# A change to a kernel

A Trainium2 kernel in raw Bass. Each change is traced through the code before it is run; then its result is given, and at the end why.

## The inputs

From the reference program:

~~~python
D_MODEL = 1024
BATCH = 1
SEQ = 512
DEPTH = 1
CHUNK = 64
Q_BLOCK = 128
POOL_WIDTH = D_MODEL // 2
POOL_WINDOWS = (2, 4, 8, 16)
N_POOL_GROUPS = len(POOL_WINDOWS)
POOL_GROUP = POOL_WIDTH // N_POOL_GROUPS
SB_HEAD_DIM = 64
SB_HEADS = (D_MODEL // 2) // SB_HEAD_DIM
SB_WIDTH = SB_HEADS * SB_HEAD_DIM
IN_WIDTH = POOL_WIDTH + 3 * SB_WIDTH
N_BRANCHES = 2
D_FF = 4 * D_MODEL
RMS_EPS = 1e-6
DEPTH_2 = 2
N_META = 16
N_A_LAYERS = DEPTH_2 // 2
N_B_LAYERS = DEPTH_2 - N_A_LAYERS
NORM_EPS = 1e-6
GDN_QK_HEADS = 8
GDN_V_HEADS = 16
GDN_DK = 128
GDN_DV = 128
GDN_CONV = 4
GDN_CHUNK = 64
GDN_QK_W = GDN_QK_HEADS * GDN_DK
GDN_V_W = GDN_V_HEADS * GDN_DV
GDN_CONV_W = 2 * GDN_QK_W + GDN_V_W
GDN_IN_W = GDN_CONV_W + GDN_V_W + 2 * GDN_V_HEADS
MLA_HEADS = 16
MLA_NOPE = 128
MLA_ROPE = 64
MLA_V = 128
MLA_Q_RANK = 256
MLA_KV_RANK = 128
MLA_QK = MLA_NOPE + MLA_ROPE
MLA_V_W = MLA_HEADS * MLA_V
MLA_IN_W = MLA_Q_RANK + MLA_V_W
ROPE_THETA = 10000.0
def setup_inputs(seed=0):
    out = dict(first_inputs(seed))
    for name, value in second_inputs(seed + 1).items():
        if name != "x":
            out[name + "_2"] = value
    return out
def setup_inputs(seed=0):
    import zlib
    import numpy as np
    out = dict(_drawn_inputs(seed))
    spreads = {}
    factors = {'pool_scale': 3.732,
     'b_gate': 8.0,
     'g_post_mix': 3.021,
     'g_pre_mlp': 3.278,
     'g_post_mlp': 3.426,
     'pre_norm_2': 2.696,
     'post_norm_2': 3.822,
     'gdn_out_norm_2': 5.064,
     'kv_norm_2': 5.725,
     'kv_latent_norm_2': 5.904,
     'mla_q_latent_norm_2': 8.0}
    for name, (base, spread) in spreads.items():
        noise = np.random.default_rng([zlib.crc32(name.encode()), seed]).standard_normal(out[name].shape)
        drawn = base * np.exp(spread * noise) if base else spread * noise
        out[name] = __import__('jax').numpy.asarray(drawn.astype(out[name].dtype))
    for name, factor in factors.items():
        out[name] = (out[name] * factor).astype(out[name].dtype)
    return out
~~~

## The kernel

This version passes the check below. Parts that the changes do not touch are left out, as marked.

~~~python
import concourse.bass as bass
import numpy as np
from concourse import mybir
from contextlib import ExitStack
F32 = mybir.dt.float32
FR = mybir.dt.float32r
BF16 = mybir.dt.bfloat16
ALU = mybir.AluOpType
ACT = mybir.ActivationFunctionType
AX = mybir.AxisListType
P = 128
D = 1024
KT = D // P
SEQ, META = 512, 16
T = META + SEQ
HALF = T // 2
PW = KT * P
RING = 4
AHEAD = 2
NG = 4
HG = 4
QUERY_TILES = (0, 2, 1, 3)
CHUNKS = 5
# ... lines 24 to 31 left out
P_GDN = P_FF + 64
P_KV = P_GDN + 64
P_MLA = P_KV + 5
# ... lines 35 to 57 left out
def two(ap):
    return ap.rearrange("p (a b) -> p a b", a=2)
def build(nc, A, out):
    ctx = ExitStack()
    with ctx:
        def sb(name, cols, dt=F32):
            return ctx.enter_context(nc.sbuf_tensor(name, [P, cols], dt))
# ... lines 65 to 68 left out
        X = sb("x_res", KT * T)[:].rearrange("p (k t) -> p k t", k=KT)
        x_home = nc.dram_tensor("x_home", (P, KT, T), F32).ap()
        mats = sb("mats", NMAT * P)[:].rearrange("p (m n) -> p m n", m=NMAT)
        cols = sb("cols", NCOL)
        conv_w = sb("conv_w", NG * 32)
        rows_ab = sb("rows_ab", 32)
        rope = sb("rope", 2 * T)[:].rearrange("p (a t) -> p a t", a=2)
        small = sb("small", 768)
        with nc.sbuf_tensor("wp_s", [P, 1024], FR) as wpt:
            wp_s = wpt[:].rearrange("p (h n) -> p h n", h=2)
        qs_f = sb("qs_f", 1024)
        with nc.sbuf_tensor("wba_s", [P, 2 * 256 + 96], FR) as wba_all:
            pass
        wba_f = sb("wba_f", 2 * 256 + 96)
        wba_s = wba_all[:, 0:512].rearrange("p (h k n) -> p h k n", h=2, k=KT)
# ... lines 84 to 91 stand in the diff
        F = sb("work", 9408)
        with nc.sbuf_tensor("y_split", [P, 2 * KT * T], FR) as yt:
            Y = yt[:].rearrange("p (h k t) -> p h k t", h=2, k=KT)
        OV = sb("ov", 2 * KT * T)
        with nc.sbuf_tensor("aux", [P, 3200], FR) as AUX:
            pass
        AX2 = sb("aux_f", 3200)
        wp_raw = small[:, 0:512]
        wba_raw = small[:, 512:768]
        krope = small[:, 0:T]
        PS = ctx.enter_context(nc.psum_tensor("ps", [P, 8, 512], F32))
        def acc2(b):
            return PS[:, b:b + 2, 0:HALF]
        def norm_scratch(t, base, n):
            v = [t[:, base + i * T:base + i * T + n] for i in range(6)]
            return dict(sq=v[0:2], sum=v[2], rs=v[3], tmp=v[4:6])
# ... lines 108 to 113 stand in the diff
        vt = vtf.rearrange("p (s c) -> p s c", s=4)
        aprob = F[:, 2048 + 8 * SEQ:2048 + 8 * SEQ + 1280]
        ABS, SPF = (ab0, ab1), (sp0, sp1)
        ge = (F[:, 8192:8704], F[:, 8704:9216])
        gate_home = [gates[:, m, :] for m in range(4)]
        gate_home += [qs_f[:, 0:SEQ], qs_f[:, SEQ:2 * SEQ], F[:, 7424:7936], AX2[:, 2560:3072]]
# ... lines 120 to 124 left out
        pa, pb, pc = (F[:, 4096 + i * (PADC + SEQ):4096 + (i + 1) * (PADC + SEQ)] for i in range(3))
# ... lines 126 to 134 left out
        accT = F[:, 0:KT * T].rearrange("p (k t) -> p k t", k=KT)
# ... lines 136 to 143 left out
        TN = [quad(OV, 2560 + 512 * c) for c in range(CHUNKS)]
        AT = [quad(OV, 5120 + 512 * c) for c in range(CHUNKS)]
        U = [quad(AX2, 512 * c) for c in range(CHUNKS)]
        S = quad(OV, 7680)
        CL = (quad(F, 8448), quad(AX2, 2560))
        QS = (quad(qs_f, 0), quad(qs_f, 512))
        C0 = QS
        VB, KD, R, VN, QD, SQO, RO = (quad(OV, 512 * i) for i in range(7))
        SD = quad(OV, 4112)
        zrow = (small[:, 0:T], wba_f[:, 0:T], F[:, 8448:8448 + T], AX2[:, 2560:2560 + T])
        zsig = OV[:, 3584:3584 + T]
# ... lines 155 to 162 stand in the diff
        al_e = OV[:, 3440:3456]
        ba_f = OV[:, 3456:3456 + T]
        spare = mats.rearrange("p m n -> p (m n)")
        PR = (spare[:, 1792:1792 + 272], OV[:, 0:T])
        PT = (OV[:, 528:912].rearrange("p (c n) -> p c n", c=3),
              OV[:, 912:1552].rearrange("p (c n) -> p c n", c=CHUNKS))
        rq = (OV[:, 528:1040], OV[:, 1040:1552])
        VT = OV[:, 1552:4112].rearrange("p (c n) -> p c n", c=CHUNKS)
        YM = yt[:, 4112:8208].rearrange("p (h k t) -> p h k t", h=2, k=4)
        mz = (qs_f[:, 0:SEQ], qs_f[:, SEQ:2 * SEQ], spare[:, 1280:1792], spare[:, 128:640])
        mzsig = wba_f[:, 0:SEQ]
        FILL = (5, 1)
        TAIL = (4, 6, 5, 1)
        sems = {}
        def sem(name):
            if name not in sems:
                sems[name] = ctx.enter_context(nc.semaphore(name))
            return sems[name]
# ... lines 181 to 183 left out
        used = sem("panel_used")
        def mat(i, n=P):
            return mats[0:n, i, 0:n]
        def col(name, i=0, n=P):
            return cols[0:n, COL[name] + i:COL[name] + i + 1]
        def turn(p, i, length):
            return p if i is None else p + i * length
        def split_high(act, p, i=None, length=0):
            s = p % RING
            rounds = 16 * (p // RING + 1)
            act.wait_ge(landed[s], rounds if i is None else rounds + i * (16 * length // RING))
            if p >= RING:
                act.wait_ge(used, turn(p - RING + 1, i, length))
            act.activation(wsp[:, s, 0, :], raw[:, s, :], ACT.Copy).then_inc(hi_ready, 1)
        def split_low(pool, p, i=None, length=0):
            s = p % RING
            pool.wait_ge(hi_ready, turn(p + 1, i, length))
            pool.tensor_tensor(wsp[:, s, 1, :], raw[:, s, :], wsp[:, s, 0, :].bitcast(F32),
                               ALU.subtract).then_inc(lo_ready, 1)
# ... lines 203 to 206 left out
        def mm3t(pe, b, wh, wl, x, k, start, stop):
            for a in range(2):
                c = slice(a * HALF, (a + 1) * HALF)
                last = mm3(pe, PS[:, b + a, 0:HALF], wh, wl, x[:, 0, k, c], x[:, 1, k, c], start, stop)
            return last
        def panel(p, kt):
            s = p % RING
            c = slice(kt * P, (kt + 1) * P)
            return wsp[:, s, 0, c], wsp[:, s, 1, c]
        def tile_512(pe, p, b, x, i=None, length=0, x_ready=None, signal=True):
            pe.wait_ge(lo_ready, turn(p + 1, i, length))
            for kt in range(KT):
                if x_ready is not None:
                    pe.wait_ge(*split_ready(x_ready, kt + 1))
                last = mm3(pe, PS[:, b, :], *panel(p, kt), x[:, 0, kt, META:T], x[:, 1, kt, META:T],
                           kt == 0, kt == KT - 1)
            last.then_inc(used, 1)
# ... lines 224 to 230 left out
        NORMS = ["n1", "nA", "n2", "nB", "n3", "nC", "n4", "nD"]
        SPLITS = ["n1", "n2", "n3", "n4", "n5"]
        ADDS = ["nA", "nB", "nC", "nD"]
        ON_PE = ["n2", "n3", "n4"]
        ON_DVE = ["n1", "nA", "nB", "nC", "nD"]
        def nth(tag, k, per=KT, among=NORMS):
            return per * among.index(tag) + k
        def split_ready(tag, k):
            return sem("norm_lo"), nth(tag, k, among=SPLITS)
        def added(tag, k):
            return sem("norm_added_pool" if k % 2 else "norm_added"), nth(tag, k // 2 + 1, KT // 2, among=ADDS)
        def squares_read(tag, k):
            if tag in ON_PE:
                return sem("norm_acc"), nth(tag, k + 1, among=ON_PE)
            return sem("norm_sum"), nth(tag, max(1, k), KT - 1, among=ON_DVE)
        def norm_square(act, tag, src, N, kt, ready=None):
            if ready is not None:
                act.wait_ge(*ready(kt))
            if kt >= 2:
                act.wait_ge(*squares_read(tag, kt - 2))
            act.activation(N["sq"][kt % 2], src(kt), ACT.Square).then_inc(sem("norm_sq"), 1)
        def norm_squares(act, tag, src, N, ready=None):
            for kt in range(KT):
                norm_square(act, tag, src, N, kt, ready)
        def norm_sum_step(dve, tag, N, kt):
            dve.wait_ge(sem("norm_sq"), nth(tag, kt + 1))
            if kt > 1:
                dve.wait_ge(*squares_read(tag, kt - 1))
            dve.tensor_tensor(N["sum"], N["sq"][0] if kt == 1 else N["sum"], N["sq"][kt % 2],
                              ALU.add).then_inc(sem("norm_sum"), 1)
        def norm_sum(dve, tag, N):
            for kt in range(1, KT):
                norm_sum_step(dve, tag, N, kt)
        def norm_mean(pe, tag, N, wide, b=4, m=MEAN_D):
            if tag in ON_PE:
                for kt in range(KT):
                    pe.wait_ge(sem("norm_sq"), nth(tag, kt + 1))
                    for a in range(2 if wide else 1):
                        w = HALF if wide else SEQ
                        last = pe.matmul(PS[:, b + a, 0:w], mat(m), N["sq"][kt % 2][:, a * w:(a + 1) * w],
                                         start=kt == 0, stop=kt == KT - 1)
                    last.then_inc(sem("norm_acc"), 1)
                return
            pe.wait_ge(*squares_read(tag, KT - 1))
            if wide:
                pe.matmul(PS[:, b, 0:HALF], mat(m), N["sum"][:, 0:HALF], start=True, stop=True)
                last = pe.matmul(PS[:, b + 1, 0:HALF], mat(m), N["sum"][:, HALF:T], start=True, stop=True)
            else:
                last = pe.matmul(PS[:, b, :], mat(m), N["sum"], start=True, stop=True)
            last.then_inc(sem("norm_mean"), 1)
        def norm_rsqrt(act, tag, N, wide, b=4):
            if tag in ON_PE:
                act.wait_ge(*squares_read(tag, KT - 1))
            else:
                act.wait_ge(sem("norm_mean"), nth(tag, 1, 1, among=ON_DVE))
            src = acc2(b) if wide else PS[:, b, :]
            dst = two(N["rs"]) if wide else N["rs"]
            act.activation(dst, src, ACT.Ln, bias=col("eps")).then_inc(sem("norm_ln"), 1)
            act.wait_ge(sem("norm_ln"), nth(tag, 1, 1))
            act.activation(N["rs"], N["rs"], ACT.Exp, scale=-0.5).then_inc(sem("norm_rs"), 1)
        def norm_apply(dve, tag, src, gain, N, lo_at, need=None):
            dve.wait_ge(sem("norm_rs"), nth(need or tag, 1, 1))
            for kt in range(KT + 1):
                if kt < KT:
                    if kt >= 2:
                        dve.wait_ge(*split_ready(tag, kt - 1))
                    dve.scalar_tensor_tensor(out=N["tmp"][kt % 2], in0=src(kt), scalar=col(gain, kt),
                                             in1=N["rs"], op0=ALU.mult, op1=ALU.mult)\
                       .then_inc(sem("norm_scaled"), 1)
                if kt:
                    dve.wait_ge(sem("norm_hi"), nth(tag, kt, among=SPLITS))
                    dve.tensor_tensor(lo_at(1, kt - 1), N["tmp"][(kt - 1) % 2],
                                      lo_at(0, kt - 1).bitcast(F32), ALU.subtract)\
                       .then_inc(sem("norm_lo"), 1)
        def norm_high(act, tag, N, at):
            for kt in range(KT):
                act.wait_ge(sem("norm_scaled"), nth(tag, kt + 1, among=SPLITS))
                act.activation(at(0, kt), N["tmp"][kt % 2], ACT.Copy).then_inc(sem("norm_hi"), 1)
        def norm_add(dve, tag, src, gain, N, c):
            dve.wait_ge(sem("norm_rs"), nth(tag, 1, 1))
            for kt in range(KT):
                if kt >= 2:
                    dve.wait_ge(*added(tag, kt - 2))
                dve.scalar_tensor_tensor(out=N["tmp"][kt % 2], in0=src(kt), scalar=col(gain, kt),
                                         in1=N["rs"], op0=ALU.mult, op1=ALU.mult)\
                   .then_inc(sem("norm_branch"), 1)
                if kt % 2 == 0:
                    dve.wait_ge(sem("norm_branch"), nth(tag, kt + 1, among=ADDS))
# ... lines 319 to 324 stand in the diff
                pool.tensor_tensor(X[:, kt, c], X[:, kt, c], N["tmp"][1], ALU.add)\
                    .then_inc(sem("norm_added_pool"), 1)
        REAL, ALL = slice(META, T), slice(0, T)
        def hs(c):
            return lambda part, kt: HS[:, part, kt, c]
# ... lines 330 to 349 left out
        def sigmoid(act, count, buf, out_ap):
            act.wait_ge(sem("sig_min"), count)
            act.activation(buf, buf, ACT.Ln, bias=1.0).then_inc(sem("sig_ln"), 1)
            act.wait_ge(sem("sig_ln"), count)
            act.activation(out_ap, buf, ACT.Exp, scale=-1.0).then_inc(sem("sigmoid"), 1)
# ... lines 355 to 365 left out
        def _(sp):
            for q in range(4):
                sp.dma_start(X[:, 2 * q:2 * q + 2, META:T], A["x"][:, 2 * q:2 * q + 2, :]).then_inc(sem(f"x_in{q}"), 16)
# ... lines 369 to 374 left out
            sp.dma_start(X[:, :, 0:META], A["meta"]).then_inc(sem("late_in"), 16)
            sp.dma_start(conv_w[:, :], A["conv"]).then_inc(sem("late_in"), 16)
            sp.dma_start(rows_ab[:, :], A["rows"]).then_inc(sem("late_in"), 16)
            sp.dma_start(rope, A["rope"]).then_inc(sem("late_in"), 16)
# ... lines 379 to 392 left out
        def _(pool):
# ... lines 394 to 399 left out
            pool.memset(F[:, 0:KT * SEQ], 0.0).then_inc(sem("acc_zero"), 1)
# ... lines 401 to 404 left out
            pool.memset(F[:, 0:KT * T], 0.0).then_inc(sem("acc_zero"), 1)
            def gdn_group(g, first):
# ... lines 407 to 416 left out
                def first_level(c):
# ... lines 418 to 423 left out
                    pool.tensor_tensor(C0[k % 2][0:n, :, 0:n], M[c][0:n, :, 0:n],
                                       mats[0:n, LEVEL, 0:n].unsqueeze(1).to_broadcast([n, HG, n]),
                                       ALU.mult).then_inc(sem("g_c0"), 1)
# ... lines 427 to 444 left out
                for s, (l, c) in enumerate(STEPS):
                    n = tokens(c)[1]
                    if s == 0 and not first:
# ... lines 448 to 450 left out
                    pool.tensor_tensor(CL[s % 2][0:n, :, 0:n], M[c][0:n, :, 0:n],
                                       mats[0:n, LEVEL + l, 0:n].unsqueeze(1).to_broadcast([n, HG, n]),
                                       ALU.mult).then_inc(sem("g_cl"), 1)
                    if s in (5, 9):
                        low(10 + (s - 5) // 4)
                if not first:
# ... lines 457 to 467 stand in the diff
                    p, i, length = mla_panel(j, g)
                    split_low(pool, p + AHEAD, i, length)
            mla_loop(pool, mla_group)
            for t in range(4):
                split_low(pool, PANELS - 4 + AHEAD + t)
            norm_add_odd(pool, "nD", N2r, REAL)
        @block.scalar
        def _(act):
            act.preload_act_table_set("natural_log_exp_and_others")
            norm_squares(act, "n1", lambda k: X[:, k, REAL], N1, ready=lambda k: (sem(f"x_in{k // 2}"), 16))
            act.wait_ge(sem("consts_in"), 32)
            act.activation(ones_r[:, 0, :], mats[:, NEG_TRI, :], ACT.Copy).then_inc(sem("const_act"), 1)
            act.activation(ones_r[:, 1, :], mats[:, NEG_ONES, :], ACT.Copy).then_inc(sem("const_act"), 1)
            act.activation(mats_b[:, 0, :], mats[:, IDENT, :], ACT.Copy).then_inc(sem("const_act"), 1)
            act.activation(mats_b[:, 1, :], mats[:, MASK_SB, :], ACT.Copy).then_inc(sem("const_act"), 1)
            act.activation(mats_b[:, 2, :], mats[:, MASK_MLA, :], ACT.Copy).then_inc(sem("const_act"), 1)
# ... lines 484 to 488 left out
            act.activation(wp_s[:, 0, :], wp_raw, ACT.Copy).then_inc(sem("wp_hi"), 1)
            act.activation(wba_s[:, 0, :, :], wba_raw.rearrange("p (k n) -> p k n", k=KT), ACT.Copy)\
               .then_inc(sem("wp_hi"), 1)
            act.activation(wba_all[:, 512:608], mats[:, ONES, 0:96], ACT.Copy).then_inc(sem("wp_hi"), 1)
            for g in range(2):
                split_high(act, P_U + g + AHEAD)
            def pool_front(g):
                act.wait_ge(used, P_U + g + 1)
                if g:
                    act.wait_ge(sem("pool_lo"), g)
                act.activation(pa[:, PADC:], PS[:, POOL_BANKS[g], :], ACT.Copy).then_inc(sem("proj_ev"), 1)
# ... lines 500 to 503 left out
                act.activation(pool_c[g % 2][0], pool_r[g % 2], ACT.Copy).then_inc(sem("pool_hi"), 1)
            def pool_back(g):
                act.wait_ge(sem("pool_scaled"), g + 1)
                act.activation(Y[:, 0, g, REAL], pool_r[g % 2], ACT.Copy).then_inc(sem("pool_y"), 1)
# ... lines 508 to 512 left out
            def pair(i, first=False):
                front = P_PAIR + 5 * i
                for j, dst in enumerate((qf, kf, vf)):
                    if j == 2 or not first:
                        split_high(act, front + AHEAD + j)
                    act.wait_ge(used, front + j + 1)
# ... lines 519 to 641 left out
            act.dma_start(x_home, X).then_inc(sem("x_moved"), 16)
            def gdn_group(g, first):
# ... lines 644 to 665 left out
                    act.activation(two(l2r[t % 2]), acc2(6), ACT.Ln, bias=col("eps")).then_inc(sem("l2_ln"), 1)
                    act.wait_ge(sem("l2_ln"), c)
                    act.activation(l2r[t % 2], l2r[t % 2], ACT.Exp, scale=-0.5).then_inc(sem("l2_rs"), 1)
                def decays(c):
# ... lines 670 to 673 left out
                    for h in range(HG):
                        act.activation(e[:, h, :], PS[0:n, DECAY_BANK[c], h * P:h * P + n], ACT.Abs,
                                       scale=-1.0, bias=smg[0:n, 2, c, h:h + 1]).then_inc(sem("g_eabs"), 1)
# ... lines 677 to 726 left out
                for s, (l, c) in enumerate(STEPS):
# ... lines 728 to 735 left out
                    act.activation(QS[s % 2][0:rows, :, start:n],
                                   PS[0:rows, s % 2, :].rearrange("p (h n) -> p h n", h=HG)[:, :, start:n],
                                   ACT.Copy).then_inc(sem("g_qs"), 1)
                    if s in (5, 9):
                        split_ahead(10 + (s - 5) // 4)
                def norm_o(c):
# ... lines 742 to 746 left out
                    act.activation(RO[:, :, 0:n], bank(2, n), ACT.Ln, bias=col("eps")).then_inc(sem("g_oln"), 1)
# ... lines 748 to 750 left out
                def exp_z(t):
                    act.wait_ge(sem("z_copy"), gst(g, 4, t + 1))
                    if t:
                        act.wait_ge(sem("z_silu"), gst(g, 4, t))
                    act.activation(zsig, zrow[t], ACT.Exp, scale=-1.0).then_inc(sem("sig_exp"), 1)
                def sigmoid_z(t):
                    sigmoid(act, nth_z(g, t), zsig, zsig)
                def high_y(t):
                    act.wait_ge(sem("z_y0"), gst(g, 4, t + 1))
                    act.wait_ge(sem("z_y"), gst(g, 4, t + 1))
                    act.activation(YX[:, 0, t, :], zrow[t], ACT.Copy).then_inc(sem("z_hi"), 1)
                for c in range(CHUNKS):
                    n = tokens(c)[1]
                    at = gst(g, CHUNKS, c + 1)
                    if c:
# ... lines 766 to 768 left out
                        act.activation(QD[:, :, 0:n], bank(2, n), ACT.Exp).then_inc(sem("g_eg"), 1)
# ... lines 770 to 773 left out
                    act.activation(VN[0:n, :, :], PS[0:n, 3, :].rearrange("p (h n) -> p h n", h=HG),
                                   ACT.Copy).then_inc(sem("g_vns"), 1)
# ... lines 776 to 780 left out
                    act.activation(SQO[:, :, 0:n], bank(4, n), ACT.Square).then_inc(sem("g_sqo"), 1)
                    if c < 4:
                        sigmoid_z(c)
                norm_o(CHUNKS - 1)
                if first:
                    act.wait_ge(sem("x_moved"), 16)
                else:
                    p, i, length = gdn_panel(15, g)
                    act.wait_ge(used, turn(p + 1, i, length))
# ... lines 790 to 828 stand in the diff
                def split_ahead(j):
                    if j < last_panel:
                        p, i, length = mla_panel(j, g)
                        split_high(act, p + AHEAD, i, length)
                def exp_z(t):
                    act.wait_ge(sem("z_copy"), gst(g, 4, 16 + t + 1))
                    if t:
                        act.wait_ge(sem("z_silu"), gst(g, 4, 16 + t))
                    act.activation(mzsig, mz[t], ACT.Exp, scale=-1.0).then_inc(sem("sig_exp"), 1)
                split_ahead(0)
                act.wait_ge(sem("m_kn"), gst(g, 1, 1))
                for h in range(HG):
                    act.activation(two(KN[:, h, :]), acc2(2 * h), ACT.Copy).then_inc(sem("kn_ev"), 1)
                split_ahead(1)
                act.wait_ge(sem("z_y"), gst(g, 4, 16))
                if not first:
                    for t in range(4):
                        act.activation(YM[:, 0, t, :], mz[t], ACT.Copy).then_inc(sem("z_hi"), 1)
                split_ahead(2)
                p, i, length = mla_panel(2, g)
                act.wait_ge(used, turn(p + 1, i, length))
# ... lines 850 to 888 left out
            for t in range(4):
                act.activation(YM[:, 0, t, :], mz[t], ACT.Copy).then_inc(sem("z_hi"), 1)
# ... lines 891 to 895 left out
        def _(dve):
# ... lines 897 to 921 left out
            def pool_front(g):
                steps = g * (g + 1) // 2
                dve.wait_ge(sem("proj_ev"), g + 1)
                src, w = pa, 1
                for k in range(g + 1):
                    dst = (pb, pc)[k % 2]
# ... lines 928 to 932 left out
                    src, w = dst, 2 * w
# ... lines 934 to 1034 left out
            dve.memset(tiny[:, 8:9], 0.0).then_inc(sem("g_add"), 8)
# ... lines 1036 to 1062 left out
            def gdn_group(g, first):
# ... lines 1064 to 1112 left out
                def attend(c):
                    n = tokens(c)[1]
                    k = ORDER.index(c)
                    src = PS[0:META, 4, 2 * P:4 * P].rearrange("p (h n) -> p h n", h=2)[:, :, 0:META] \
# ... lines 1117 to 1135 left out
                    dve.tensor_copy(two(zrow[t]), acc2(6 if t else 0)).then_inc(sem("z_copy"), 1)
# ... lines 1137 to 1211 left out
                    dve.wait_ge(sem("z_copy"), gst(g, 4, t + 1))
# ... lines 1213 to 1232 left out
                    dve.wait_ge(sem("g_add"), gst(g, 8, m + 1 - 8))
                    dve.tensor_tensor(two(accT[:, m, :]), two(accT[:, m, :]), acc2(6), ALU.add)\
                       .then_inc(sem("g_add"), 1)
                for c in range(CHUNKS):
# ... lines 1237 to 1261 left out
                    if c < LATER:
                        if c:
                            dve.wait_ge(sem("g_su"), later)
                        for q in range(2):
                            dve.tensor_tensor(KD[0:n, 2 * q:2 * q + 2, :],
                                              PS[0:n, 0, q * P:(q + 1) * P].unsqueeze(1).to_broadcast([n, 2, P]),
                                              smg[0:n, 4, c, 2 * q:2 * q + 2].unsqueeze(2).to_broadcast([n, 2, P]),
                                              ALU.mult).then_inc(sem("g_kd"), 1)
                    if c:
# ... lines 1271 to 1275 left out
                        dve.tensor_tensor(by_pair(QD[:, :, 0:n]), by_pair(QD[:, :, 0:n]),
                                          pairs(QKV[:, 2:4, o:o + n], P, n), ALU.mult).then_inc(sem("g_qd"), 1)
# ... lines 1278 to 1281 left out
                    if c < LATER:
                        dve.wait_ge(sem("g_su"), gst(g, LATER, c + 1))
                        if c:
                            dve.wait_ge(sem("g_s1"), gst(g, LATER - 1, c))
                            dve.tensor_tensor(S, SD, bank(5, P, P), ALU.add).then_inc(sem("g_s"), 1)
# ... lines 1287 to 1299 left out
                low_y(3)
            mla_loop(dve, gdn_group)
            for m in range(8):
                if m % 2 == 0:
                    dve.wait_ge(used, P_KV - 4 + m // 2 + 1)
# ... lines 1305 to 1333 stand in the diff
                dve.wait_ge(sem("z_hi"), count)
                dve.tensor_tensor(YM[:, 1, t, :], mz[t], YM[:, 0, t, :].bitcast(F32), ALU.subtract)\
                   .then_inc(sem("z_lo"), 1)
            def mla_group(g, first):
                def panel_used(j):
                    p, i, length = mla_panel(j, g)
                    dve.wait_ge(used, turn(p + 1, i, length))
# ... lines 1341 to 1345 left out
                for q in range(2):
                    if q:
                        dve.wait_ge(sem("qr_done"), gst(g, 2, 1))
                    dve.scalar_tensor_tensor(out=rq[0], in0=PS[:, 5 + q, :], scalar=float(192 ** -0.5),
                                             in1=rope[:, 0, META:T], op0=ALU.mult, op1=ALU.mult)\
                       .then_inc(sem("qr_t"), 1)
                    dve.scalar_tensor_tensor(out=rq[1], in0=PS[:, (7 + q) % 8, :], scalar=float(192 ** -0.5),
                                             in1=rope[:, 1, META:T], op0=ALU.mult, op1=ALU.mult)\
                       .then_inc(sem("qr_t"), 1)
                    dve.wait_ge(sem("qr_t"), gst(g, 4, 2 * q + 2))
                    dve.tensor_tensor(QR[:, q, :], rq[0], rq[1], ALU.add)\
                       .then_inc(sem("qr_done"), 1)
                if not first:
                    for t in range(4):
# ... lines 1360 to 1366 stand in the diff
                    dve.tensor_tensor(mz[t], mz[t], mzsig, ALU.mult).then_inc(sem("z_silu"), 1)
                def gate_y(t):
                    dve.wait_ge(sem("z_silu"), gst(g, 4, 16 + t + 1))
                    dve.wait_ge(sem("m_oev"), gst(g, 16, 4 * t + 4))
                    dve.tensor_tensor(mz[t], QN[:, t, :], mz[t], ALU.mult).then_inc(sem("z_y"), 1)
                def add_out(m):
                    if m % 2:
                        panel_used(7 + m // 2)
                    else:
                        dve.wait_ge(sem("out_half"), gst(g, 4, 4 * (NG - 1) + m // 2 + 1 - 4))
# ... lines 1377 to 1379 left out
                for u in range(17):
# ... lines 1381 to 1404 left out
                    if u:
# ... lines 1406 to 1410 left out
                        if b:
                            src, dst = PS[:, 2, 0:P * (i + 1)], PT[1][:, 1:i + 2, :]
                        else:
                            src, dst = PS[:, 0, 0:P * (i + 2)], PT[0][:, 0:i + 2, :]
                        dve.tensor_copy(dst, src.rearrange("p (c n) -> p c n", n=P)).then_inc(sem("m_pts"), 1)
# ... lines 1416 to 1421 left out
            for m in range(8):
                if m % 2 == 0:
                    dve.wait_ge(used, PANELS - 4 + m // 2 + 1)
# ... lines 1425 to 1430 left out
        def _(pe):
# ... lines 1432 to 1590 left out
            def gdn_group(g, first):
                def ready(j):
# ... lines 1593 to 1617 left out
                def grams(b, c, t):
                    o, n = tokens(c)
                    for q in range(2):
                        if c == 0:
                            dst = PS[0:n, 4, (t + q) * P:(t + q) * P + n]
                        else:
                            at = (2 * ((c - 1) % 2) + q) * P
                            dst = PS[:, b + (c - 1) // 2, at:at + P]
# ... lines 1626 to 1641 left out
                    pe.wait_ge(sem("z_copy"), gst(g, 4, 0))
                    pe.wait_ge(sem("g_add"), gst(g, 8, 0))
# ... lines 1644 to 1738 left out
                        pe.wait_ge(sem("z_copy"), gst(g, 4, 1))
# ... lines 1740 to 1753 left out
                        pe.wait_ge(sem("z_copy"), gst(g, 4, 2))
# ... lines 1755 to 1773 left out
                            pe.wait_ge(sem("z_copy"), gst(g, 4, t))
# ... lines 1775 to 1786 left out
                        pe.wait_ge(sem("z_copy"), gst(g, 4, 4))
                    else:
                        pe.wait_ge(sem("g_add"), gst(g, 8, m))
# ... lines 1790 to 1860 left out
            pe.wait_ge(sem("g_vb"), CHUNKS * NG)
            pe.wait_ge(sem("g_oln"), CHUNKS * NG)
            for t in range(4):
                pe.wait_ge(lo_ready, P_KV - 4 + t + 1)
                for half in range(2):
                    m = 2 * t + half
                    if m >= 2:
                        pe.wait_ge(sem("g_add"), 8 * NG + m - 1)
                    for kt in range(4):
                        if m == 0:
# ... lines 1871 to 1898 stand in the diff
                def panel_split(j):
                    p, i, length = mla_panel(j, g)
                    pe.wait_ge(lo_ready, turn(p + 1, i, length))
                def part(j, kt):
                    return panel(mla_panel(j, g)[0], kt)
                def fill_z(t, half):
                    if half == 0:
                        panel_split(3 + t)
                        if t >= 2:
                            pe.wait_ge(sem("z_copy"), gst(g, 4, 16 + t - 1))
# ... lines 1909 to 1911 left out
                    if half:
                        last.then_inc(used, 1)
                def fill_out(m):
                    if m % 2 == 0:
                        panel_split(7 + m // 2)
                    if m < 2:
                        pe.wait_ge(sem("z_copy"), gst(g, 4, 16 + 3 + m))
                    else:
                        pe.wait_ge(sem("m_add"), gst(g, 8, m - 1))
                    for kt in range(4):
                        if m == 0:
                            pe.wait_ge(sem("z_lo"), gst(g, 4, 16 - 4 + kt + 1))
                        last = mm3(pe, PS[:, FILL[m % 2], :], *part(7 + m // 2, 4 * (m % 2) + kt),
                                   YM[:, 0, kt, :], YM[:, 1, kt, :], kt == 0, kt == 3)
                    last.then_inc(used if m % 2 else sem("out_half"), 1)
                def fill(k):
                    if k < 8:
                        fill_z(k // 2, k % 2)
                    elif not first:
                        fill_out(k - 8)
                panel_split(0)
                if not first:
# ... lines 1934 to 1939 stand in the diff
                        c = slice(a * HALF, (a + 1) * HALF)
                        last = mm3(pe, PS[:, 2 * h + a, 0:HALF], *part(0, h), ckv[:, 0, c], ckv[:, 1, c],
                                   True, True)
                last.then_inc(sem("m_kn"), 1)
                s = P_MLA % RING
                for c in range(CHUNKS):
                    o = tokens(c)[0]
                    pe.wait_ge(sem("kn_ev"), gst(g, 4, c // 2 + 1))
# ... lines 1948 to 1953 stand in the diff
                    if q:
                        pe.wait_ge(sem("v_ev"), gst(g, 5, 5))
                    for h in range(HG):
                        b = (5 + h) % 8 if q == 0 else 1 + h
                        if b == 0:
                            pe.wait_ge(sem("v_ev"), gst(g, 5, 1))
                        for kt in range(2):
                            last = mm3(pe, PS[:, b, :], *part(1 + q, 2 * h + kt),
                                       cq[:, 0, kt, :], cq[:, 1, kt, :], kt == 0, kt == 1)
                    last.then_inc(used, 1)
# ... lines 1964 to 1967 left out
                for u in range(18):
# ... lines 1969 to 1987 left out
                    if 1 <= u <= 16:
# ... lines 1989 to 1994 left out
                        for c in range(i + 2):
                            o, n = tokens(c)
                            if b:
                                dst = PS[0:n, 3, 0:P] if c == 0 else PS[:, 2, (c - 1) * P:c * P]
                            else:
                                dst = PS[0:n, 0, c * P:(c + 1) * P]
# ... lines 2001 to 2015 left out
                pe.matmul(PS[:, 7, 0:2], part(j, 0)[0], cq[:, 0, 0, 0:2],
                          start=True, stop=True).then_inc(used, 1)
# ... lines 2018 to 2033 left out
def host_layout(inp):
# ... lines 2035 to 2113 left out
    rope = np.stack([np.tile(cos, (4, 1)), np.tile(np.concatenate([-sin, sin]), (2, 1))], axis=1)
# ... lines 2115 to 2133 left out
~~~

## The check

Each version is built for the chip and then run in the instruction-level simulator with its race detector on. The run must end, and the outputs must be finite and agree with the reference within bounds. A version can fail by a data race, a semaphore race, a deadlock, NaN or inf, wrong values, a read of memory that it has not written, or a refusal by the build. The simulator fills memory that was never written with NaN and refuses most reads of bytes that still belong to an earlier tile.

## Change 1, to the kernel above

~~~diff
--- before.py
+++ after.py
@@ -84,8 +84,10 @@
         ones_r = sb("ones_r", 2 * P, FR)[:].rearrange("p (m n) -> p m n", m=2)
         mats_b = sb("mats_b", 3 * P, BF16)[:].rearrange("p (m n) -> p m n", m=3)
         HS = sb("h_split", 2 * KT * T, FR)[:].rearrange("p (h k t) -> p h k t", h=2, k=KT)
-        sm = sb("sm", 6 * CHUNKS * 16)[:].rearrange("p (a c n) -> p a c n", a=6, c=CHUNKS)
-        smg = sb("smg", 6 * CHUNKS * HG)[:].rearrange("p (a c n) -> p a c n", a=6, c=CHUNKS)
+        sm_all = sb("sm", 6 * CHUNKS * (16 + HG))
+        sm = sm_all[:, 0:6 * CHUNKS * 16].rearrange("p (a c n) -> p a c n", a=6, c=CHUNKS)
+        smg = sm_all[:, 6 * CHUNKS * 16:].rearrange("p (a c n) -> p a c n", a=6, c=CHUNKS)
+        gate_rs = sm_all[:, 0:SEQ]
         cwg = sb("cwg", 32)
         negb = sb("negb", 16)
         tiny = sb("tiny", 16)
@@ -108,6 +110,7 @@
         N1 = norm_scratch(F, 6208, SEQ)
         N2 = norm_scratch(OV, 0, T)
         N2r = norm_scratch(OV, 0, SEQ)
+        NK = norm_scratch(F, 4224, T)
         gates = F[:, 0:8192].rearrange("p (m t) -> p m t", m=16)
         att = F[:, 2048:8192].rearrange("p (m t) -> p m t", t=SEQ)
         qf, kf, vf, vtf, ab0, ab1, sp0, sp1 = (att[:, i, :] for i in range(8))
@@ -155,8 +158,11 @@
         KN = F[:, 4224:4224 + 4 * T].rearrange("p (h t) -> p h t", h=HG)
         QN = F[:, 6336:6336 + 4 * SEQ].rearrange("p (h t) -> p h t", h=HG)
         QR = F[:, 8384:8384 + 2 * SEQ].rearrange("p (h t) -> p h t", h=2)
-        rt = (OV[:, 2400:2400 + T], OV[:, 2930:2930 + T])
-        rk = (OV[:, 3600:3600 + T], OV[:, 5000:5000 + T])
+        rt = (F[:, 7392:7392 + T], F[:, 7920:7920 + T])
+        rk = (F[:, 8448:8448 + T], wba_f[:, 0:T])
+        qlat = tuple(v[:, 0:SEQ] for v in NK["tmp"])
+        qsq = tuple(v[:, 0:SEQ] for v in NK["sq"])
+        qrs = NK["sum"][:, 0:SEQ]
         ckv = AUX[:, 0:2 * T].rearrange("p (h t) -> p h t", h=2)
         cq = AUX[:, 2 * T:2 * T + 4 * SEQ].rearrange("p (h k t) -> p h k t", h=2, k=2)
         ba_e = OV[:, 3200:3440].rearrange("p (a c n) -> p a c n", a=3, c=CHUNKS)
@@ -319,6 +325,14 @@
                     dve.tensor_tensor(X[:, kt, c], X[:, kt, c], N["tmp"][0], ALU.add)\
                        .then_inc(sem("norm_added"), 1)
             dve.wait_ge(*added(tag, KT - 1))
+        def gained_high(act, tag, kt, dst, src, gain, ready=None):
+            if ready is not None:
+                act.wait_ge(*ready)
+            act.activation(dst, src, ACT.Copy, scale=col(gain, kt)).then_inc(sem("norm_hi"), 1)
+        def gained_low(dve, tag, kt, dst, src, gain, hi):
+            dve.wait_ge(sem("norm_hi"), nth(tag, kt + 1, among=SPLITS))
+            dve.scalar_tensor_tensor(out=dst, in0=src, scalar=col(gain, kt), in1=hi.bitcast(F32),
+                                     op0=ALU.mult, op1=ALU.subtract).then_inc(sem("norm_lo"), 1)
         def norm_add_odd(pool, tag, N, c):
             for kt in range(1, KT, 2):
                 pool.wait_ge(sem("norm_branch"), nth(tag, kt + 1, among=ADDS))
@@ -457,11 +471,11 @@
                     for j in range(12, 16):
                         low(j)
             mla_loop(pool, gdn_group)
-            for t in range(4):
+            for t in range(5):
                 split_low(pool, P_KV - 4 + AHEAD + t)
-            norm_add_odd(pool, "nC", N2, ALL)
+            norm_add_odd(pool, "nC", NK, ALL)
             pool.memset(F[:, 0:KT * T], 0.0).then_inc(sem("acc_zero"), 1)
-            for p in range(P_KV + AHEAD, P_MLA + AHEAD):
+            for p in range(P_KV + AHEAD + 1, P_MLA + AHEAD):
                 split_low(pool, p)
             def mla_group(g, first):
                 for j in range(MLA_FIRST if first else 12):
@@ -790,39 +804,50 @@
                 for t in range(4):
                     high_y(t)
             mla_loop(act, gdn_group)
-            for t in range(4):
-                split_high(act, P_KV - 4 + AHEAD + t)
+            def square_out(k):
+                norm_square(act, "nC", lambda m: accT[:, m, :], NK, k, lambda m: (sem("g_add"), 8 * NG + m + 1))
+            split_high(act, P_KV - 2)
+            split_high(act, P_KV - 1)
+            for k in range(6):
+                square_out(k)
+                if k % 2:
+                    split_high(act, P_KV + k // 2)
             act.wait_ge(used, P_KV)
-            act.dma_start(X, x_home).then_inc(sem("x_moved"), 16)
-            norm_squares(act, "nC", lambda k: accT[:, k, :], N2, ready=lambda k: (sem("g_add"), 8 * (NG + 1)))
-            norm_rsqrt(act, "nC", N2, True)
-            norm_squares(act, "n4", lambda k: X[:, k, :], N2, ready=lambda k: added("nC", k))
-            norm_rsqrt(act, "n4", N2, True)
-            split_high(act, P_KV + AHEAD)
-            norm_high(act, "n4", N2, hs(ALL))
-            act.wait_ge(used, P_KV + 1)
-            act.activation(two(N2["sq"][0]), acc2(0), ACT.Square).then_inc(sem("lat_act"), 1)
+            for q in range(4):
+                act.dma_start(X[:, 2 * q:2 * q + 2, :], x_home[:, 2 * q:2 * q + 2, :]).then_inc(sem(f"x_in{q}"), 16)
+            square_out(6)
+            square_out(7)
+            norm_rsqrt(act, "nC", NK, True)
+            split_high(act, P_KV + 3)
+            for k in range(KT):
+                gained_high(act, "n4", k, Y[:, 0, k, :], X[:, k, :], "kv_norm", ready=added("nC", k))
+                norm_square(act, "n4", lambda m: X[:, m, :], NK, k)
+            for k in range(KT):
+                gained_high(act, "n5", k, HS[:, 0, k, REAL], X[:, k, REAL], "pre_norm_1")
+            norm_rsqrt(act, "n4", NK, True, b=6)
+            split_high(act, P_KV + 4)
+            act.wait_ge(sem("lat_dve"), 1)
+            act.activation(NK["sq"][0], rt[1], ACT.Square).then_inc(sem("lat_act"), 1)
+            split_high(act, P_KV + 5)
             act.wait_ge(sem("lat_pe"), 1)
-            act.activation(two(rt[0]), acc2(6), ACT.Ln, bias=col("eps")).then_inc(sem("lat_act"), 1)
+            act.activation(two(rt[0]), acc2(0), ACT.Ln, bias=col("eps")).then_inc(sem("lat_act"), 1)
             act.wait_ge(sem("lat_act"), 2)
             act.activation(rt[0], rt[0], ACT.Exp, scale=-0.5).then_inc(sem("lat_act"), 1)
-            act.wait_ge(sem("lat_dve"), 1)
+            act.wait_ge(sem("lat_dve"), 6)
+            act.activation(qsq[0], qlat[0], ACT.Square).then_inc(sem("lat_act"), 1)
+            act.wait_ge(sem("lat_dve"), 7)
             act.activation(ckv[:, 0, :], rt[1], ACT.Copy).then_inc(sem("lat_act"), 1)
-            split_high(act, P_KV + AHEAD + 1)
-            split_high(act, P_KV + AHEAD + 2)
-            act.wait_ge(used, P_KV + 3)
-            norm_high(act, "n5", N2, hs(ALL))
+            act.activation(gate_rs, NK["rs"][:, META:T], ACT.Copy).then_inc(sem("lat_act"), 1)
+            split_high(act, P_KV + 6)
+            act.wait_ge(sem("lat_dve"), 9)
+            act.activation(qsq[1], qlat[1], ACT.Square).then_inc(sem("lat_act"), 1)
+            act.wait_ge(sem("lat_pe"), 2)
+            act.activation(qrs, PS[:, 3, :], ACT.Ln, bias=col("eps")).then_inc(sem("lat_act"), 1)
+            act.wait_ge(sem("lat_act"), 8)
+            act.activation(qrs, qrs, ACT.Exp, scale=-0.5).then_inc(sem("lat_act"), 1)
             for t in range(2):
-                split_high(act, P_KV + AHEAD + 3 + t)
-                act.wait_ge(used, P_KV + 3 + t + 1)
-                act.activation(N2r["sq"][t], PS[:, t, :], ACT.Square).then_inc(sem("lat_act"), 1)
-            act.wait_ge(sem("lat_pe"), 2)
-            act.activation(N2r["rs"], PS[:, 4, :], ACT.Ln, bias=col("eps")).then_inc(sem("lat_act"), 1)
-            act.wait_ge(sem("lat_act"), 7)
-            act.activation(N2r["rs"], N2r["rs"], ACT.Exp, scale=-0.5).then_inc(sem("lat_act"), 1)
-            for t in range(2):
-                act.wait_ge(sem("lat_dve"), 6 + 2 * t)
-                act.activation(cq[:, 0, t, :], N2r["tmp"][t], ACT.Copy).then_inc(sem("lat_act"), 1)
+                act.wait_ge(sem("lat_dve"), 10 + 2 * t)
+                act.activation(cq[:, 0, t, :], qlat[t], ACT.Copy).then_inc(sem("lat_act"), 1)
             SCALE = float(192 ** -0.5)
             def mla_group(g, first):
                 last_panel = MLA_FIRST if first else 12
@@ -1305,29 +1330,60 @@
                 dve.wait_ge(sem("g_add"), 8 * (NG - 1) + m + 1)
                 dve.tensor_tensor(two(accT[:, m, :]), two(accT[:, m, :]), acc2(2 * (m % 2)), ALU.add)\
                    .then_inc(sem("g_add"), 1)
-            dve.wait_ge(sem("x_moved"), 32)
-            norm_sum(dve, "nC", N2)
-            norm_add(dve, "nC", lambda k: accT[:, k, :], "post_norm_0", N2, ALL)
+                if m >= 2:
+                    norm_sum_step(dve, "nC", NK, m - 1)
+            norm_sum_step(dve, "nC", NK, 7)
+            def low_kv(k):
+                gained_low(dve, "n4", k, Y[:, 1, k, :], X[:, k, :], "kv_norm", Y[:, 0, k, :])
+            def low_in(k):
+                gained_low(dve, "n5", k, HS[:, 1, k, REAL], X[:, k, REAL], "pre_norm_1", HS[:, 0, k, REAL])
+            dve.wait_ge(sem("norm_rs"), nth("nC", 1, 1))
+            for k in range(KT):
+                if k >= 2:
+                    dve.wait_ge(*added("nC", k - 2))
+                dve.scalar_tensor_tensor(out=NK["tmp"][k % 2], in0=accT[:, k, :], scalar=col("post_norm_0", k),
+                                         in1=NK["rs"], op0=ALU.mult, op1=ALU.mult)\
+                   .then_inc(sem("norm_branch"), 1)
+                if k % 2 == 0:
+                    dve.wait_ge(sem(f"x_in{k // 2}"), 32)
+                    dve.wait_ge(sem("norm_branch"), nth("nC", k + 1, among=ADDS))
+                    dve.tensor_tensor(X[:, k, :], X[:, k, :], NK["tmp"][0], ALU.add).then_inc(sem("norm_added"), 1)
+                else:
+                    if k > 1:
+                        low_kv(k - 2)
+                    low_kv(k - 1)
+            low_kv(KT - 1)
             dve.memset(tiny[:, 8:9], 0.0).then_inc(sem("m_add"), 8)
-            norm_apply(dve, "n4", lambda k: X[:, k, :], "kv_norm", N2, hs(ALL))
+            for k in range(6):
+                low_in(k)
+            dve.wait_ge(used, P_KV + 3)
+            dve.wait_ge(sem("norm_rs"), nth("n4", 1, 1))
+            dve.tensor_tensor(two(rt[1]), acc2(0), two(NK["rs"]), ALU.mult).then_inc(sem("lat_dve"), 1)
+            low_in(6)
+            low_in(7)
+            dve.tensor_tensor(two(rk[0]), acc2(2), two(rope[:, 0, :]), ALU.mult).then_inc(sem("lat_dve"), 1)
+            dve.tensor_tensor(two(rk[1]), acc2(4), two(rope[:, 1, :]), ALU.mult).then_inc(sem("lat_dve"), 1)
+            dve.wait_ge(sem("lat_dve"), 3)
+            dve.tensor_tensor(rk[0], rk[0], rk[1], ALU.add).then_inc(sem("lat_dve"), 1)
+            dve.wait_ge(sem("lat_dve"), 4)
+            dve.tensor_tensor(krope, rk[0], NK["rs"], ALU.mult).then_inc(sem("lat_dve"), 1)
+            def scaled_latent(t):
+                dve.wait_ge(used, P_KV + 3 + t + 1)
+                dve.tensor_tensor(qlat[t], PS[:, 6 + t, :], NK["rs"][:, META:T], ALU.mult).then_inc(sem("lat_dve"), 1)
+            scaled_latent(0)
             dve.wait_ge(sem("lat_act"), 3)
-            dve.scalar_tensor_tensor(out=two(rt[1]), in0=acc2(0), scalar=col("kv_latent_norm"), in1=two(rt[0]),
+            dve.scalar_tensor_tensor(out=rt[1], in0=rt[1], scalar=col("kv_latent_norm"), in1=rt[0],
                                      op0=ALU.mult, op1=ALU.mult).then_inc(sem("lat_dve"), 1)
-            dve.wait_ge(sem("lat_act"), 4)
+            dve.wait_ge(sem("lat_act"), 5)
             dve.tensor_tensor(ckv[:, 1, :], rt[1], ckv[:, 0, :].bitcast(F32), ALU.subtract)\
                .then_inc(sem("lat_dve"), 1)
-            dve.wait_ge(used, P_KV + 3)
-            dve.tensor_tensor(two(rk[0]), acc2(2), two(rope[:, 0, :]), ALU.mult).then_inc(sem("lat_dve"), 1)
-            dve.tensor_tensor(two(rk[1]), acc2(4), two(rope[:, 1, :]), ALU.mult).then_inc(sem("lat_dve"), 1)
-            dve.wait_ge(sem("lat_dve"), 4)
-            dve.tensor_tensor(krope, rk[0], rk[1], ALU.add).then_inc(sem("lat_dve"), 1)
-            norm_apply(dve, "n5", lambda k: X[:, k, :], "pre_norm_1", N2, hs(ALL), need="n4")
+            scaled_latent(1)
             for t in range(2):
-                dve.wait_ge(sem("lat_act"), 8)
-                dve.scalar_tensor_tensor(out=N2r["tmp"][t], in0=PS[:, t, :], scalar=col("q_latent_norm", t),
-                                         in1=N2r["rs"], op0=ALU.mult, op1=ALU.mult).then_inc(sem("lat_dve"), 1)
-                dve.wait_ge(sem("lat_act"), 9 + t)
-                dve.tensor_tensor(cq[:, 1, t, :], N2r["tmp"][t], cq[:, 0, t, :].bitcast(F32), ALU.subtract)\
+                dve.wait_ge(sem("lat_act"), 9)
+                dve.scalar_tensor_tensor(out=qlat[t], in0=qlat[t], scalar=col("q_latent_norm", t),
+                                         in1=qrs, op0=ALU.mult, op1=ALU.mult).then_inc(sem("lat_dve"), 1)
+                dve.wait_ge(sem("lat_act"), 10 + t)
+                dve.tensor_tensor(cq[:, 1, t, :], qlat[t], cq[:, 0, t, :].bitcast(F32), ALU.subtract)\
                    .then_inc(sem("lat_dve"), 1)
             dve.wait_ge(sem("acc_zero"), 3)
             def low_y(t, count):
@@ -1360,7 +1416,7 @@
                         low_y(t, gst(g, 4, 16 - 4 + t + 1))
                 def copy_z(t):
                     panel_used(3 + t)
-                    dve.tensor_copy(mz[t], PS[:, FILL[t % 2], :]).then_inc(sem("z_copy"), 1)
+                    dve.tensor_tensor(mz[t], PS[:, FILL[t % 2], :], gate_rs, ALU.mult).then_inc(sem("z_copy"), 1)
                 def silu_z(t):
                     dve.wait_ge(sem("z_copy"), gst(g, 4, 16 + t + 1))
                     dve.wait_ge(sem("sigmoid"), nth_mz(g, t))
@@ -1871,28 +1927,32 @@
                             pe.wait_ge(sem("z_lo"), 4 * NG - 4 + kt + 1)
                         last = mm3t(pe, 2 * half, *panel(P_KV - 4 + t, 4 * half + kt), YX, kt, kt == 0, kt == 3)
                 last.then_inc(used, 1)
-            norm_mean(pe, "nC", N2, True)
-            norm_mean(pe, "n4", N2, True)
+            norm_mean(pe, "nC", NK, True)
             pe.wait_ge(lo_ready, P_KV + 3)
-            pe.wait_ge(sem("norm_rs"), nth("n4", 1, 1))
+            pe.wait_ge(sem("norm_rs"), nth("nC", 1, 1))
             for kt in range(KT):
                 pe.wait_ge(*split_ready("n4", kt + 1))
                 for t in range(3):
-                    last = mm3t(pe, 2 * t, *panel(P_KV + t, kt), HS, kt, kt == 0, kt == KT - 1)
+                    last = mm3t(pe, 2 * t, *panel(P_KV + t, kt), Y, kt, kt == 0, kt == KT - 1)
                     if kt == KT - 1:
                         last.then_inc(used, 1)
+                pe.wait_ge(sem("norm_sq"), nth("n4", kt + 1))
+                for a in range(2):
+                    last = pe.matmul(PS[:, 6 + a, 0:HALF], mat(MEAN_D), NK["sq"][kt % 2][:, a * HALF:(a + 1) * HALF],
+                                     start=kt == 0, stop=kt == KT - 1)
+                last.then_inc(sem("norm_acc"), 1)
+            pe.wait_ge(sem("norm_ln"), nth("n4", 1, 1))
+            tile_512(pe, P_KV + 3, 6, HS, x_ready="n5")
             pe.wait_ge(sem("lat_act"), 1)
             for a in range(2):
-                last = pe.matmul(PS[:, 6 + a, 0:HALF], mat(MEAN_128), N2["sq"][0][:, a * HALF:(a + 1) * HALF],
+                last = pe.matmul(PS[:, a, 0:HALF], mat(MEAN_128), NK["sq"][0][:, a * HALF:(a + 1) * HALF],
                                  start=True, stop=True)
             last.then_inc(sem("lat_pe"), 1)
-            pe.wait_ge(sem("lat_dve"), 2)
-            for t in range(2):
-                tile_512(pe, P_KV + 3 + t, t, HS, x_ready="n5" if t == 0 else None)
-            pe.wait_ge(sem("lat_act"), 6)
+            tile_512(pe, P_KV + 4, 7, HS)
+            pe.wait_ge(sem("lat_act"), 7)
             pe.wait_ge(sem("lat_dve"), 5)
             for t in range(2):
-                last = pe.matmul(PS[:, 4, :], mat(MEAN_256), N2r["sq"][t], start=t == 0, stop=t == 1)
+                last = pe.matmul(PS[:, 3, :], mat(MEAN_256), qsq[t], start=t == 0, stop=t == 1)
             last.then_inc(sem("lat_pe"), 1)
             pe.wait_ge(sem("lat_dve"), 9)
             def mla_group(g, first):
@@ -1934,6 +1994,8 @@
                     pe.wait_ge(sem("z_copy"), gst(g, 4, 16))
                     pe.wait_ge(sem("m_add"), gst(g, 8, 0))
                 for h in (2, 3, 0, 1):
+                    if h == 1 and first:
+                        pe.wait_ge(sem("lat_act"), 8)
                     if h == 0 and not first:
                         pe.wait_ge(sem("m_oev"), gst(g, 16, 0))
                     for a in range(2):
@@ -1948,6 +2010,8 @@
                     last = mm3(pe, PS[:, c, :], ckv[:, 0, o:o + P], ckv[:, 1, o:o + P],
                                wsp[:, s, 0, 512:1024], wsp[:, s, 1, 512:1024], True, True)
                 last.then_inc(used, 1)
+                if first:
+                    pe.wait_ge(sem("lat_dve"), 13)
                 for q in range(2):
                     panel_split(1 + q)
                     pe.wait_ge(sem("kn_ev"), gst(g, 4, 4))
~~~

### Trace

1. Hunks in order.
- `sm` and `smg` become slices of `sm_all` (600 columns), and `gate_rs` is its first 512.
- `NK` is a norm scratch at F 4224.
- `rt`, `rk[0]` move to F, `rk[1]` to `wba_f`. `qlat`, `qsq`, `qrs` alias NK.
- `gained_high`/`gained_low` split x·gain, touching `norm_hi`/`norm_lo`.
- Pool: five splits before the odd adds, then four.
- ACT: nC squares interleaved with splits, X reloaded in four DMAs on `x_in{q}`, n4 split into Y, n5 into HS, new `lat_act` sequence.
- DVE: sum steps inside the add loop, adds interleaved with low parts, new `lat_dve` sequence.
- `copy_z` multiplies by `gate_rs`.
- PE: n4 mean in banks 6,7, latents in 6,7, small means in 0,1 and 3.
- `mla_group`: two waits when `first`.

2. Layout. `sm_all` has 480+120 = 600 columns, the old total. `gate_rs` overlies `sm` and 32 columns of `smg`; it is written after GDN ends and `sm` has no later printed use. NK: sq 4224 and 4752, sum 5280, rs 5808, tmp 6336 and 6864, ending at 7392. rt 7392-7920 and 7920-8448, rk[0] 8448-8976, inside 9408. accT ends at 4224, so nothing overlaps within the phase.

3. Does Y clash with OV? `y_split` is freed before `ov` of equal size is allocated, so the two can share bytes. The norm scratch and rt/rk have left OV, so Y may fill it. The first ACT write to Y follows `act.wait_ge(used, P_KV)`, after the last YX matmul. PR, PT, rq and VT come back in `mla_group`, after PE has issued past the Y matmuls and its later completions have been waited on. Closed.

4. Panels. ACT order is P_KV-2, -1, 0, +1, +2, then +3, +4, +5, +6. Pool: `range(5)` gives P_KV-2..P_KV+2, then P_KV+3..P_KV+6, the same order. Each `split_high(p)` waits `used >= p-3`: P_KV+2 needs P_KV-1, met by the panel P_KV-2 matmuls, whose split came earlier.

5. nC squares against the add loop. `g_add` is 32 before the final loop, so m gives 33+m = `8*NG+m+1`. Square 2 waits for sum step 1, issued after m=2. That add needs `used >= P_KV-2`, and panel P_KV-3 was split earlier. Square 4 waits for step 2, after m=3; step 2 needs square 2. Step 4 (m=5) needs square 4, behind `split_high(P_KV+1)`, which needs P_KV-2. Step 6 (m=7) needs square 6, which waits for `used` P_KV and the m=6 add; neither needs step 6. Step 7 needs square 7, which waits for `g_add` of m=7 and sum step 5. No cycle.

6. X reload. `x_in{q}` reaches 16 from the initial load, on which ACT itself waited. The second 16 is awaited as 32 at k=0,2,4,6. Pool's odd add k waits for `norm_branch` k+1, incremented after DVE passed that pair's wait. The store had finished by `x_moved` 16. Other waits on these semaphores would be in omitted lines. Closed on the printed ones.

7. Interleave of nC adds, n4 parts and PE. At k=1 DVE does branch 1 and `low_kv(0)`, needing hi 0, which needs add 0. At k=3: `low_kv(1)` needs Pool's add 1, already enabled; `low_kv(2)` needs hi 2 after square 1. Hi 3 sits behind square 2, which waits for `norm_acc` 1 from PE kt=0, needing low 0. At k=7: low 5 needs hi 5, behind square 4, needing PE kt=2, needing low 2; low 6 needs square 5, so PE kt=3 and low 3. Last, low 7 needs square 6, so kt=4, low 4. All already issued.
Did dropping the wait on `added(tag, KT-1)` expose X[7]? `low_kv(7)` waits for hi 7, and ACT waited for `added("nC", 7)`.

8. Pool's memset of F[0:4224]. It follows the odd add 7, which waits for the eighth `norm_branch`; all accT reads by DVE precede it, and ACT's squares precede the mean. Closed.

9. n4 statistics. PE writes banks 6,7 beside 0-5, each bank with its own start. Banks 4,5 were read by nC's Ln; PE waits `norm_rs` nC. Banks 0-3 were read by DVE's adds, before sum step 7, which `norm_mean` awaits. ACT overwrites rs after `added` 7, hence after all branch reads. `tile_512(P_KV+3, 6)` waits for n4's `norm_ln`, freeing both 6 and 7.

10. `lat_dve`: 1 rt[1], 2 and 3 rk, 4 rk sum, 5 krope, 6 qlat[0], 7 rt[1] scaled, 8 ckv low, 9 qlat[1], 10/11 and 12/13 for the two cq. `lat_act`: 1 square, 2 Ln, 3 Exp, 4 qsq[0], 5 ckv high, 6 gate_rs, 7 qsq[1], 8 Ln, 9 Exp, 10, 11 copies. Each semaphore has one incrementing engine. ACT's 6, 7, 9, 10+2t and DVE's 3, 5, 9, 10+t match.
A same-engine read-after-write on VectorE or ScalarE needs a wait or an explicit drain; the Trainium skill's VectorE page reports stale reads measured with no semaphore between the two. rk is covered by `lat_dve` 3 and 4; rt[1] by `lat_act` 3, after ACT waited `lat_dve` 1; qlat by `lat_act` 9; qrs by `lat_act` 8 on ACT.

11. Can the latent chain lock? DVE's first product needs `used` P_KV+3, from the n4 loop only. Tile P_KV+3 needs `low_in(7)`, issued after that product without further wait on PE. `lat_act` 1 needs only `lat_dve` 1. `lat_pe` 1 follows tile P_KV+3. Tile P_KV+4 needs lo P_KV+5, split before the square. MEAN_256 needs `lat_act` 7, hence `lat_dve` 9, hence tile P_KV+4. No cycle.

12. Banks there. MEAN_128 writes 0,1 after rt[1] was read (through `lat_act` 1). MEAN_256 writes 3 after `lat_dve` 5, past the rk reads. sq[0] becomes qsq[0] after ACT waited `lat_pe` 1. In `mla_group`, h=2,3 take banks 4-7: `lat_dve` 9 frees 6 and 7. h=0 takes 0,1: `lat_act` 7 covers that Ln. h=1 takes 2,3: the new wait `lat_act` 8 covers Ln on bank 3. V tiles wait `kn_ev`.

13. KN over NK: ACT reaches the KN copies after waiting `lat_dve` 12, so qrs and rs are read. qsq[1] was read by PE before `lat_pe` 2. QN over qlat: the new `pe.wait_ge(sem("lat_dve"), 13)` precedes the q matmuls whose results fill it. It also covers both halves of cq. QR over rt[1] and rk[0] follows the same wait. ckv is complete at `lat_dve` 8.

14. Values. n5 keeps x·gain without rs; the q latents multiply by rs, the gate by `gate_rs`, kv and krope by rs. The rs row commutes with the matmul because it depends on the token only, and both norms used n4's statistics before (`need="n4"`). `gate_rs` (`lat_act` 6) is written before DVE passes 9.

15. Legality. Each DVE product has at most one PSUM input, SBUF operands all start at partition 0, and PSUM is written by PE alone. ACT `Copy` with a column scale fits the ScalarE page of the Trainium skill, which allows a per-partition scale and a multiply on that engine.

16. Nothing found fails. The riskiest new access is the QN and KN reuse of qlat and qrs; QN is closed by `lat_dve` 13 and KN by ACT's own `lat_dve` 12. The residue is omitted lines. Forecast: it passes.

Verdict before the run: it passes the check (chance of passing: 86 in 100).

### Result

The version passed the check. It also gave the right result on a Trainium2 chip.

## Why change 1 passed

A near version deadlocked:

~~~text
DeadlockException: Deadlock detected!
simulate(): machine quiescent with 32 timeline(s) still parked — deadlock:
  core 0 I-11907: parked on SemWait { wait: SyncWait { sync_type: semaphore, id: 105, ant_name: Some("lo_ready"), wait_mode: sem_ge_imm, wait_value: Some(179), wait_reg: None }, receive_overhead_ns: 12 }
  core 0 I-13431: parked on SemWait { wait: SyncWait { sync_type: semaphore, id: 105, ant_name: Some("lo_ready"), wait_mode: sem_ge_reg, wait_value: None, wait_reg: Some("SP_tmp_95") }, receive_overhead_ns: 0 }
[cut]
~~~

From that version to this one:

~~~diff
--- before.py
+++ after.py
@@ -472,9 +472,9 @@
                         low(j)
             mla_loop(pool, gdn_group)
-            for t in range(4):
+            for t in range(5):
                 split_low(pool, P_KV - 4 + AHEAD + t)
             norm_add_odd(pool, "nC", NK, ALL)
             pool.memset(F[:, 0:KT * T], 0.0).then_inc(sem("acc_zero"), 1)
-            for p in range(P_KV + AHEAD, P_MLA + AHEAD):
+            for p in range(P_KV + AHEAD + 1, P_MLA + AHEAD):
                 split_low(pool, p)
             def mla_group(g, first):
~~~

The easiest place to break was the point where PE starts the n4 loop. It first waits `pe.wait_ge(lo_ready, P_KV + 3)`, so Pool must have split panel P_KV+2. The line that keeps this right is `for t in range(5):`, which splits P_KV-2 to P_KV+2 before `norm_add_odd(pool, "nC", NK, ALL)`.

With `range(4)` that split stands behind Pool's odd adds, and a cycle closes:
- Pool's add 7 needs the eighth `norm_branch`.
- DVE issues the sixth branch at k=5, then stops in `low_kv(3)`, which needs the fourth n4 `norm_hi`.
- ACT issues that high part only after n4's square 2, which waits for the first n4 `norm_acc`.
- PE produces it at kt=0, behind `lo_ready`, and the missing increment is Pool's.

The deadlock message has I-11907 parked on `lo_ready` at 179. This is likely PE's P_KV+3 wait, because P_KV's value is not printed and that line of the message names no engine.

The deciding rule comes from the code: the adds became interleaved with low parts that need PE, so every panel PE wants first must be split before the adds that wait behind those low parts (here Pool's add 7). The passing version also gave the right result on a chip. The near version on a chip was not run.

The trace in hindsight. The forecast was right. Step 7 came closest: it followed hi 3 to square 2 and to PE kt=0, which is most of the cycle. It then gave PE only "needing low 0" as a requirement and never took up `pe.wait_ge(lo_ready, P_KV + 3)`. Step 4 recounted `range(5)` correctly, but compared it only with ACT's order, not with its place before the odd adds. The riskiest line was therefore passed without being named as a risk. The layout sums, `lat_dve` 1 to 13 and `lat_act` 1 to 11 recount as written. Steps 6 and 16 leaned on left-out lines, and the pass settles those doubts for the simulator's schedule.

To carry over. When adds on one queue become interleaved with work that needs the matmul loop, check that every panel the loop waits for up front is split before the adds that wait behind that work, on the queue that does both.
